# A change to a kernel

A Trainium2 kernel in raw Bass. Each change is traced through the code before it is run; then its result is given, and at the end why.

## The inputs

From the reference program:

~~~python
D_MODEL = 1024
BATCH = 1
SEQ = 512
DEPTH = 2
DEC_BATCH = 8
DEC_SEQ = 16
PAST_LEN = 512
CHUNK = 64
QBLOCK = 128
N_A = DEPTH // 2
N_B = DEPTH - N_A
H_A = 4
DK_A = D_MODEL // 2 // H_A
DV_A = D_MODEL // H_A
KD_A = H_A * DK_A
VD_A = H_A * DV_A
GATE_RANK = 16
GATE_TAU = 16.0
IN_A = 2 * KD_A + 2 * VD_A + GATE_RANK
H_B = 8
NOPE = 128
ROPE = 64
V_B = D_MODEL // H_B
VD_B = H_B * V_B
Q_LORA = 384
KV_LORA = 256
IN_B = Q_LORA + VD_B
ROPE_BASE = 10000.0
EPS = 1e-6
kernel_name = "yoco_gla_mla_streaming_step"
_drawn_inputs = setup_inputs
def setup_inputs(seed: int = 0) -> dict:
    key = jax.random.key(seed)
    ks = jax.random.split(key, 24)
    f32 = jnp.float32
    def w(k, shape, fan_in):
        return jax.random.normal(k, shape, f32) * (fan_in ** -0.5)
    def g(k, shape):
        return 1.0 + 0.05 * jax.random.normal(k, shape, f32)
    return {
        "x_prompt": jax.random.normal(ks[0], (BATCH, SEQ, D_MODEL), f32),
        "x_sample": jax.random.normal(ks[1], (DEC_BATCH, DEC_SEQ, D_MODEL), f32),
        "state_gla": jax.random.normal(ks[2], (N_A, DEC_BATCH, H_A, DK_A, DV_A), f32),
        "cache_ckv": jax.random.normal(ks[3], (DEC_BATCH, PAST_LEN, KV_LORA), f32),
        "cache_krope": jax.random.normal(ks[4], (DEC_BATCH, PAST_LEN, ROPE), f32),
        "a_norm_pre": g(ks[5], (N_A, D_MODEL)),
        "a_w_in": w(ks[6], (N_A, D_MODEL, IN_A), D_MODEL),
        "a_w_gate2": w(ks[7], (N_A, GATE_RANK, KD_A), GATE_RANK),
        "a_b_gate": 0.1 * jax.random.normal(ks[8], (N_A, KD_A), f32),
        "a_head_norm": g(ks[9], (N_A, VD_A)),
        "a_w_out": w(ks[10], (N_A, VD_A, D_MODEL), VD_A),
        "a_norm_post": g(ks[11], (N_A, D_MODEL)),
        "kv_norm": g(ks[12], (D_MODEL,)),
        "kv_w_down": w(ks[13], (D_MODEL, KV_LORA + ROPE), D_MODEL),
        "kv_latent_norm": g(ks[14], (KV_LORA,)),
        "kv_w_uk": w(ks[15], (KV_LORA, H_B * NOPE), KV_LORA),
        "kv_w_uv": w(ks[16], (KV_LORA, VD_B), KV_LORA),
        "b_norm_pre": g(ks[17], (N_B, D_MODEL)),
        "b_w_in": w(ks[18], (N_B, D_MODEL, IN_B), D_MODEL),
        "b_q_norm": g(ks[19], (N_B, Q_LORA)),
        "b_w_uq": w(ks[20], (N_B, Q_LORA, H_B * (NOPE + ROPE)), Q_LORA),
        "b_w_out": w(ks[21], (N_B, VD_B, D_MODEL), VD_B),
        "b_norm_post": g(ks[22], (N_B, D_MODEL)),
    }
def setup_inputs(seed=0):
    import zlib
    import numpy as np
    out = dict(_drawn_inputs(seed))
    spreads = {}
    factors = {}
    for name, (base, spread) in spreads.items():
        noise = np.random.default_rng([zlib.crc32(name.encode()), seed]).standard_normal(out[name].shape)
        drawn = base * np.exp(spread * noise) if base else spread * noise
        out[name] = __import__('jax').numpy.asarray(drawn.astype(out[name].dtype))
    for name, factor in factors.items():
        out[name] = (out[name] * factor).astype(out[name].dtype)
    return out
~~~

## The kernel

This version passes the check below. Parts that the changes do not touch are left out, as marked.

~~~python
import concourse.bass as bass
from concourse import mybir
from contextlib import ExitStack
P = 128
D = 1024
KD = D // P
SEQ = 512
SB, SL = 8, 16
PAST = 512
NP = SEQ // P
NT = NP + 1
TOK = NT * P
HALF = TOK // 2
HA, DK, DV = 4, 128, 256
RANK = 16
HB, NOPE, ROPE, VB = 8, 128, 64, 128
RH = ROPE // 2
QL, KL = 384, 256
KQ, KC = QL // P, KL // P
EPS = 1e-6
NEG = -float(2 ** 120)
SCALE = (NOPE + ROPE) ** -0.5
PIECE = 1024
SPLIT = 512
NSTAGE = 4
NWIDE = 8
KEYS = PAST + SL
NKEYS = 3
FIRST_KEY = PAST - KEYS // 2
NBANK = 8
VG = DV + RANK
KRQ = ROPE + QL
WARM = 6
Z_ORDER = (0, HA, 2, 3, 1)
EARLY_GATE = 2
EARLY_TILES = 3
def columns(sizes):
    out, at = {}, 0
    for name, n in sizes:
        out[name] = (at, at + n)
        at += n
    return out, at
CONST, NCONST = columns((("ident", P), ("mask_p", P), ("mask_s", P), ("parity", 2), ("cos", NT * RH), ("sin", NT * RH)))
CONST_R, NCONST_R = columns((("cum_p", P + 2), ("cum_s", P + 2)))
def slabs():
    def halves(w, base, gain):
        return [[(w, k, k + 4, base, 256, gain)] for k in (0, 4)]
    def nope(h):
        return ("b_w_uq", 0, KQ, h * (NOPE + ROPE), NOPE, "b_q_norm"), ("kv_w_uk", 0, KC, h * NOPE, NOPE, None)
    def head(h):
        return *nope(h), ("w_ukT", h, h + 1, 0, KL, None)
    out = {"v0g": [[("v0g", 2 * j, 2 * j + 2, 0, VG, None)] for j in range(KD // 2)]}
    for h in range(HA):
        qk = [[("a_w_in", 0, KD, h * DK, DK, None)], [("a_w_in", 0, KD, (HA + h) * DK, DK, None)]]
# ... lines 55 to 74 left out
SLABS = slabs()
SLAB_NO = {name: n for n, name in enumerate(name for name in SLABS if name != "krq")}
SLAB_AT = {name: n % 2 for name, n in SLAB_NO.items()}
HALF_AT = {name: 0 for name in SLABS}
SLAB_AT["v0g"], SLAB_AT["krq"] = 3, 4
PITCH = {name: {"v0g": 2 * VG, "krq": 2 * KRQ}.get(name, PIECE) for name in SLABS}
# ... lines 81 to 86 left out
def halves_of(name):
    return {(SLAB_AT[name], HALF_AT[name] + i) for i in range(1 if name[0] in ("uvn", "hd") else 2)}
def slabs_before():
    held, out = {}, {}
    for name in SLABS:
        out[name] = list(dict.fromkeys(held[at] for at in sorted(halves_of(name)) if at in held))
        held.update((at, name) for at in halves_of(name))
    return out
BEFORE = slabs_before()
def steps():
    out = []
    def load(name):
        out.extend(("piece", name, j) for j in range(len(SLABS[name])))
    for k in range(KD):
        out += [("xk", k)]
        if k % 2 == 0:
            out += [("piece", "v0g", k // 2)]
        out += [("vx", k)]
    load(("g", 0))
    out += [("xn", t) for t in range(NT)]
    out += [("rq",), ("rr",), ("const",), ("piece", ("qk", 0), 0), ("gf",), ("gfh",), ("gfl",), ("plo", ("qk", 0), 0), ("vg", 0), ("gw",)]
    out += [("vg", 1), ("vg", 2), ("g0", 0), ("g0", 1), ("g0", 2), ("glT",), ("g0x", 0), ("g0x", 1), ("piece", ("qk", 0), 1)]
    out += [("z", u) for u in Z_ORDER] + [("g0x", 2), ("qp", 0), ("plo", ("qk", 0), 1)]
    out += [("ln", 0), ("lg", 0), ("ln", HA), ("lg", HA), ("ln", 2), ("lg", 2), ("lgh", 0), ("lgh", HA), ("ln", 3), ("lg", 3), ("ln", 1), ("lgh", 2), ("lg", 1), ("lgh", 3)]
    out += [("g0", 3), ("lgh", 1), ("g0", 4), ("c", 0), ("em",), ("e", 0), ("q", 0), ("qlo", 0), ("piece", ("qk", 1), 0), ("k", 0), ("klo", 0)]
    out += [("c", 1), ("kT", 0), ("c", 2), ("c", 3)]
    out += [("lds", 0)]
    for h in range(HA):
        last = h + 1 == HA
# ... lines 116 to 119 left out
        out += [("sc", h)]
        if not h:
            out += [("vo",), ("U", h), ("sclo", h), ("Slo", h), ("stp", h), ("piece", ("qk", 1), 1), ("qp", 1)]
        else:
            out += [("U", h), ("sclo", h), ("Slo", h), ("stp", h)] if last else [("sclo", h), ("U", h), ("Slo", h), ("stp", h)]
            out += [("gl", t) for t in range(EARLY_GATE)] if last else []
            load(("wo", "A", 0) if last else ("qk", h + 1))
            out += [] if last else [("gt", h), ("gts", h)]
        if last:
# ... lines 129 to 140 left out
def project_out(out, load, ph):
# ... lines 142 to 156 left out
    for t in range(NT + 4):
# ... lines 158 to 167 left out
        if t > NT:
            out += [("piece", "krq", t - NT - 1)]
        if 0 <= t - 4 < NT:
            out += [("lc", t - 4)]
def latent_layer(out, load):
    out += [("piece", "krq", 3), ("lcn",)]
    out += [("krq", t) for t in range(2)]
    load(("gb", 3))
    out += [("krq", t) for t in range(2, NT)] + [("kr",), ("cn",), ("och",), ("qs",)]
    load(("gb", 2))
    out += [("gb", 3, 0), ("cT", 0), ("cT", 1), ("gb", 3, 1), ("cT", 2), ("cT", 3)]
    load("uqr")
    out += [("gb", 2, 0), ("cT", 4)] + [("qT", t) for t in range(NT)] + [("gb", 2, 1)]
    out += [("qr", 0)]
    load(("gb", 1))
    out += [("qr", 1), ("qr", 2), ("qrT", 0), ("gb", 1, 0), ("qrT", 1), ("qr", 3), ("qrT", 2), ("qr", 4)]
    load(("gb", 0))
    out += [("gb", 1, 1), ("qrT", 3)]
    load(("uvn", 0))
    load(("uvn", 1))
    out += [("gb", 0, 0), ("qrT", 4), ("gb", 0, 1)]
    load(("hd", 0))
    load(("hd", 1))
    out += [("vh", 0, t) for t in range(NP)] + [("vh", 1, 0), ("vh", 1, 1)]
    load(("hd", 2))
    out += [("qn", 0), ("kh", 0), ("vh", 1, 2), ("vh", 1, 3), ("qabs", 0)]
    load(("hd", 3))
    prompt_heads(out, load)
    samples(out, load)
def prompt_heads(out, load):
    for h in range(-1, HB):
        if h >= 0:
            out += [("T", h, 0), ("T", h, 1)]
        if h == HB - 1:
            out += [("Oh", h - 1), ("zr", 1), ("ct", 2), ("ss", 1)]
        else:
            out += [("S", h + 1, 0), ("S", h + 1, 1), ("N", h + 1, 0), ("N", h + 1, 1)]
        if h + 2 < HB:
            out += [("qn", h + 2), ("kh", h + 2)]
        if h == 5:
            out += [("zr", 0), ("cr", 0), ("ot", 0), ("cr", 1), ("ot", 1)]
        if h == 6:
            out += [("cr", 2), ("ot", 2), ("ss", 0)]
        if h >= 0:
            out += [("O", h)] + [("Oh", h)] * (h < 6)
        if h + 2 < HB:
            out += [("qabs", h + 2)] if h != -1 else []
        if h == 0:
            out[out.index(("T", 0, 1)) + 1:out.index(("T", 0, 1)) + 1] = [("qabs", 1)]
        if 0 <= h < 4:
            load(("hd", h + 4))
        if h in (4, 5):
            out += [("ct", h - 4)]
def samples(out, load):
    for b in range(SB):
        out += [("st", b)] + [("zr", b + 2)] * (b + 2 < SB)
        if b + 3 < SB:
            out += [("cr", b + 3), ("ot", b + 3), ("ct", b + 3)]
        if b == 0:
            out += [("Oh", HB - 1)]
        if b + 2 < SB:
            out += [("ss", b + 2)]
        if b > SB - 3:
            out += [("y0", b - SB + 2)]
        if b:
            out += [("cx", b - 1)]
        out += [("sv", b), ("cs", b)]
        if b in (2, 4):
            out += [("piece", ("wo", "B", 0), b // 2 - 1)]
        elif b in (5, 6):
            out += [("piece", "uv", b - 5)]
        elif b == 7:
            load(("wo", "B", 1))
    out += [("ldk",), ("y0", 2), ("cx", SB - 1), ("y0", 3)]
PARTS = {
    "const": ("sp", "pool"), "piece": ("sp", "pool", "act", "dve"), "lds": ("sp",), "sts": ("sp",), "stp": ("sp",), "ldr": ("sp",),
    "och": ("sp",), "y0": ("pe", "act", "dve"), "oy": ("sp",), "keep": ("sp",), "ldk": ("sp",), "yt": ("pe", "act", "dve"), "rz": ("dve",), "oz": ("sp",), "sum": ("pool",), "xk": ("act", "dve"), "xn": ("act",), "vx": ("pe",), "rq": ("pool",), "rr": ("pool",), "plo": ("dve",), "g0x": ("act", "dve"), "gw": ("act", "dve"),
    "gf": ("dve",), "gfh": ("act",), "vo": ("act",), "gfl": ("dve",), "vg": ("act", "dve"), "glT": ("pe", "act"), "g0": ("pe", "act", "dve"), "em": ("act",), "xT": ("pe", "act", "dve"),
    "z": ("pe", "dve", "act"), "ln": ("act",), "lg": ("dve",), "lgh": ("act", "dve"), "qp": ("pe",), "rs": ("act",), "c": ("pe", "act"), "e": ("act",),
    "q": ("dve", "act"), "k": ("pe", "dve", "act"), "qlo": ("dve",), "klo": ("dve",),
    "v": ("pe", "act", "dve"), "vs": ("pe", "act", "dve"), "kT": ("pe", "act", "dve"), "sc": ("pe", "dve", "act"),
    "sclo": ("dve",), "gt": ("pe", "act", "dve"), "gts": ("pe", "act", "dve"), "U": ("pe", "dve", "act"),
    "Slo": ("dve",), "os": ("pe", "act", "pool", "dve"), "o": ("pe", "act", "pool", "dve"), "Us": ("pe", "dve"), "Ux": ("act",),
    "oT": ("pe", "act", "dve"), "y": ("pe", "act", "dve"), "ys": ("pe", "act", "dve"), "r": ("pool", "dve"),
    "rx": ("pool", "dve"), "lc": ("pe", "act", "dve"), "lcn": ("pool", "dve"), "gl": ("pe", "act", "dve"),
    "cn": ("act",), "cT": ("pe", "act", "dve"), "krq": ("pe", "act", "dve"), "kr": ("dve",),
    "qs": ("pool", "act"), "gb": ("pe", "act", "dve"),
    "qT": ("pe", "act", "dve"), "qr": ("pe", "dve"), "qrT": ("pe", "act", "dve"), "qn": ("pe", "act", "dve"),
    "N": ("dve",), "Oh": ("act", "dve"), "cx": ("pe", "act", "dve"), "soh": ("act", "dve"), "kh": ("pe", "act", "dve"), "vh": ("pe", "act", "dve"), "qabs": ("pe", "act", "dve"),
    "S": ("pe", "dve", "act"), "T": ("pe", "act", "dve"), "O": ("pe", "dve"), "ct": ("sp", "act", "dve"),
    "cr": ("sp", "act", "pool"), "ss": ("pe", "dve", "act"), "cs": ("sp",), "ot": ("pool",), "zr": ("pool",),
    "st": ("pe", "act"), "sv": ("pe", "dve"), "so": ("pe", "dve"),
}
def parts(step):
    if step == ("rx", NT - 1):
        return ("pool", "act")
    if step == ("c", 0):
        return ("pe",)
    if step == ("qp", 1):
        return ("pe", "act")
    if step in APART:
        return ("sp", "act")
    if step[0] == "g0" and step[1] < EARLY_TILES:
        return ("pe",)
    if step[0] == "piece" and not any(w[5] for w in SLABS[step[1]][step[2]]):
        return ("sp", "act", "dve")
    return PARTS[step[0]]
LAST_READER = {k: [e for e in p if e in ("act", "dve")][-1] for k, p in PARTS.items() if "pe" in p and len(p) > 1}
LAST_READER.update({k: "dve" for k in ("k", "sc", "U")})
LAST_READER["S"] = LAST_READER["ss"] = "act"
LAST_READER["vg"] = LAST_READER["Us"] = "dve"
STEPS = steps()
assert len(set(STEPS)) == len(STEPS)
STAGED = [s for s in STEPS if s[0] in ("piece", "ct", "cr", "cs")]
STAGED_NO = {s: n for n, s in enumerate(STAGED)}
FIRST_WIDE = STAGED_NO["cr", 2]
def share_stages():
    at, held, mine, old = 0, {}, [], []
    for n in range(len(STAGED)):
        ring = NWIDE if n >= FIRST_WIDE and STAGED[n][0] != "piece" else NSTAGE
        at = min(range(ring), key=lambda i: held.get(i, -1))
        mine.append(at)
        old.append(held.get(at))
        held[at] = n
    return mine, old
STAGE_OF, STAGE_OLD = share_stages()
def next_loads():
    out, at = {}, -1
    for n in range(len(STAGED)):
        if n < NSTAGE or n in FIRST_WEIGHTS or n == NEXT_WEIGHTS:
            continue
        old = STAGE_OLD[n] if STAGE_OLD[n] is not None else FIRST_WIDE - 2
        at = max(at, old)
        out.setdefault(at, []).append(n)
    return {n: out.get(n, []) for n in range(len(STAGED))}
STAGE_NEXT = {}
APART = [("piece", ("qk", 0), j) for j in range(2)]
def low_step(step):
    return ("plo", *step[1:]) if step in APART else step
FIRST_WEIGHTS = [STAGED_NO["piece", ("g", 0), j] for j in range(2)]
NEXT_WEIGHTS = STAGED_NO["piece", ("qk", 0), 0]
STAGE_NEXT.update(next_loads())
assert [s[1:] for s in STAGED if s[0] == "piece"] == [(name, j) for name, pieces in SLABS.items() for j in range(len(pieces))]
def stage_counts():
    count, out = [0] * NWIDE, []
    for n, step in enumerate(STAGED):
        windows = SLABS[step[1]][step[2]] if step[0] == "piece" else [("cache", 0, 1)]
        for w, k0, k1, *_ in windows:
            count[STAGE_OF[n]] += 16 * (k1 - k0 if w == "uq_rope" else 1)
        out.append(count[STAGE_OF[n]])
    return out
STAGE_COUNT = stage_counts()
def count_parts():
    at = {e: {} for e in ("pe", "act", "dve", "pool")}
    for s in STEPS:
        for e in at.keys() & set(parts(s)):
            at[e][s] = len(at[e]) + 1
    return at
AT = count_parts()
def read_out(step):
    if step == ("qp", 1):
        return "act", *step
    if step[0] == "g0" and step[1] < EARLY_TILES:
        return "dve", "g0x", step[1]
    if step[0] in ("qp", "z"):
        return "dve", {"qp": "q", "z": "lg"}[step[0]], *step[1:]
    if step == ("c", 0):
        return "act", "e", 0
    return LAST_READER[step[0]], *step
BANKED = [("vg", i) for i in range(3)] + [s for s in STEPS if "pe" in PARTS[s[0]] and s[0] != "vx"]
ONE_BANK = ("z", "g0", "gl", "vs", "gts", "lc", "qT", "kh", "vh", "qabs", "O", "sv", "cx", "y0", "ys", "yt", "krq", "os", "qr")
FIRST_BANKS = {("vg", 0): (0, 1), ("vg", 1): (2, 3), ("vg", 2): (4,), ("g0", 0): (5,), ("g0", 1): (6,), ("g0", 2): (7,), ("glT",): (0, 1),
               ("z", 0): (0,), ("z", HA): (1,), ("z", 2): (2,), ("z", 3): (3,), ("z", 1): (6,), ("qp", 0): (4, 5), ("g0", 3): (7,), ("g0", 4): (0,),
               ("c", 0): (2, 3), ("k", 0): (6, 7), ("c", 1): (0, 1), ("c", 2): (2, 3), ("kT", 0): (4, 5), ("c", 3): (6, 7)}
def bank_numbers():
    at, held, numbers, earlier = FIRST_BANKS["c", 3][-1] + 1, {}, {}, {}
    for s in BANKED:
# ... lines 345 to 352 left out
        mine = [(at + i) % NBANK for i in range(1 if one else 2)]
        numbers[s], at = mine, at + len(mine)
        earlier[s] = list(dict.fromkeys(held[m] for m in mine if m in held))
        held.update((m, s) for m in mine)
    return numbers, earlier
BANK_NO, BANK_BEFORE = bank_numbers()
USERS = {"v0g": ("vx", KD - 1), "kvc": ("lc", NT - 1), "krq": ("krq", NT - 1), "uqr": ("qr", NT - 1), "uv": ("so",)}
for _h in range(HA):
    USERS["qk", _h] = ("k", _h)
    if _h:
        USERS["v", _h] = ("vs", _h)
    USERS["g", _h] = ("g0", NT - 1) if not _h else ("gts", _h) if _h + 1 < HA else ("gl", NT - 1)
for _ph in "AB":
    for _s in range(4):
# ... lines 367 to 369 left out
for _h in range(HB):
    USERS["hd", _h] = ("qabs", _h)
for _g in range(2):
    USERS["uvn", _g] = ("vh", _g, NP - 1)
STAT = {}
for _name, _n in [(("x",), NT), (("r",), NT), (("rr",), NT), (("rrm",), NT), (("rrh",), NT), (("rh",), NT)] + [(("x1", t), 1) for t in range(NT)] \
        + [(("o", h), NT) for h in range(HA)] + [(("y", ph, t), 4) for ph in "AB" for t in range(NT)] \
        + [(("yr", ph, t), 1) for ph in "AB" for t in range(NT)] + [(("lat",), NT), (("qa",), NT)] \
        + [(("S", h, u), 2) for h in range(HB) for u in range(2)] + [(("ss", b), 2) for b in range(SB)]:
    STAT[_name] = (sum(b - a for a, b in STAT.values()), sum(b - a for a, b in STAT.values()) + _n)
NSTAT = max(b for _, b in STAT.values())
UNITS = ((3, 0), (2, 1))
C_TILES = ((0, 3), (3, 2))
KEY_UNITS = ((0, 3), (1, 2))
def program(nc, dram, outs):
    fp32, fp32r = mybir.dt.float32, mybir.dt.float32r
    ALU, ACT, AX = mybir.AluOpType, mybir.ActivationFunctionType, mybir.AxisListType
    MUL, ADD, SUB = ALU.mult, ALU.add, ALU.subtract
    (y_prompt, y_sample, st_prompt, st_sample, ckv_prompt, krope_prompt, ckv_sample, krope_sample) = outs
    kept = nc.dram_tensor("kept_rows", (P, NT, D), fp32, kind="Internal").ap()
# ... lines 390 to 397 left out
    with ctx:
        def sem(name):
            return ctx.enter_context(nc.semaphore(name))
        place = [-(-nc.sbuf_base // 64) * 64]
        def sb(name, shape, dt=fp32):
            size = 2 if dt == mybir.dt.bfloat16 else 4
            for n in shape[1:]:
                size *= n
            at = place[0]
            place[0] += -(-size // 32) * 32
            assert place[0] <= nc.sbuf_usable_end, (name, place[0], nc.sbuf_usable_end)
            return nc.alloc_sbuf_tensor_at(name, shape, dt, offset=at)
        def pair(name, shape):
            return sb(name + "_hi", shape, fp32r), sb(name + "_lo", shape, fp32r)
        def raw(ap):
            return ap.bitcast(fp32)
        def over(ap, n):
            return ap.unsqueeze(2).to_broadcast([ap.shape[0], ap.shape[1], n])
        def times(ap, n):
            return ap.unsqueeze(1).to_broadcast([ap.shape[0], n, ap.shape[1]])
# ... lines 418 to 533 left out
        def put(at, name, shape, dt=fp32):
            place[0] = at
            return sb(name, shape, dt)
# ... lines 537 to 539 left out
        sT_hi = [put((block_at[4], block_at[4] + 2 * wide, block_at[0])[i], f"sT_hi{i}", [P, KC, KEYS], fp32r) for i in range(NKEYS)]
        sT_lo = [put((block_at[4] + wide, block_at[4] + 3 * wide, block_at[0] + wide)[i], f"sT_lo{i}", [P, KC, KEYS], fp32r) for i in range(NKEYS)]
# ... lines 542 to 555 left out
        pb = [ctx.enter_context(nc.psum_tensor(f"bank{i}", [P, 2, 512], fp32)) for i in range(NBANK // 2)]
        def cst(name, p=P):
            a, b = CONST[name]
            return const[0:p, a:b]
        def cst_r(name, p=P):
            a, b = CONST_R[name]
            return const_r[0:p, a:b]
        ident = cst("ident")
        def rotary_to(t, p):
            return qS[p, :, t * P:(t + 1) * P] if t < NP else qS_s[p, :, :, :].rearrange("p b h n -> p h b n")
        def rotary_from(row, t):
            v = row[0:ROPE, :].rearrange("p (h n) -> p h n", n=P)
            return v if t < NP else v.rearrange("p h (b n) -> p h b n", n=SL)
        next_raw = rows[:, 3, D - TOK:D]
        def first_gate(t):
            return rows[:, t // 3, (t % 3 + 1) * DV:(t % 3 + 2) * DV]
        def first_cum(a, m):
            return banks(("c", 0))[0][:, a, 0:m * (P + 2)].rearrange("p (t n) -> p t n", n=P + 2)
        def late_gate(t):
            return Em[:, t * DV:(t + 1) * DV] if t < EARLY_GATE else th[:, (t - EARLY_GATE) * DV:(t - EARLY_GATE + 1) * DV]
        def latent_to(i, t):
            return cT[i][:, :, t * P:(t + 1) * P] if t < NP else cT_s[i][:, :, :]
        def values_to(g, i, t):
            return vN[:, 4:HB, i, t, :] if g == 0 else vN[:, 0:4, i, t, :]
        def by_stream(x, h):
            return x.rearrange("p k b (h n) -> p k b h n", n=SL)[:, :, :, h, :]
        def S1(name, src=None, t=None):
            a, b = STAT[name]
            src = stat if src is None else src
            return src[:, a:b] if t is None else src[:, a + t:a + t + 1]
# ... lines 586 to 593 left out
        def after(eng, who, *step):
            eng.wait_ge(done[who], AT[who][step])
        def banks(step):
            at = BANK_NO[step]
            b = pb[at[0] // 2][:, at[0] % 2:at[0] % 2 + len(at), :]
            return b, b.rearrange("p a n -> p (a n)")
        def before_bank(eng, step):
            for old in BANK_BEFORE[step]:
                after(eng, *read_out(old))
            return banks(step)
        def weights(name):
            at = HALF_AT[name] * PIECE
            return [x[:, at:] for x in slab[SLAB_AT[name]]]
        def value(h):
            return vN[:, (h + 4) % HB, :, :, :]
        def spot(n, i):
            _kind, name, j = STAGED[n]
            _w, k0, k1, _c0, cols, _g = SLABS[name][j][i]
            if name == "krq":
                wide = sum(w[4] for w in SLABS[name][j])
                at = sum(w[4] for w in SLABS[name][j][:i])
                return stage[STAGE_OF[n]][:, 0:(k1 - k0) * wide].rearrange("p (k n) -> p k n", n=wide)[:, :, at:at + cols]
            at = sum((w[2] - w[1]) * w[4] for w in SLABS[name][j][:i])
            return stage[STAGE_OF[n]][:, at:at + (k1 - k0) * cols].rearrange("p (k n) -> p k n", n=cols)
        def staged_as(kind, step):
            x = stage[STAGE_OF[STAGED_NO[step]]]
            if kind == "cr":
                return x[:, 0:PAST]
            return x[:, :].rearrange("p (k n) -> p k n", n=PAST if kind == "ct" else KL)
        def used(name, j):
            return sum((w[2] - w[1]) * w[4] for w in SLABS[name][j])
        block = ctx.enter_context(nc.Block())
        @block.sync
        def _(sp):
            def load_stage(n):
                step = STAGED[n]
                if STAGE_OLD[n] is None and n >= NSTAGE:
                    after(sp, "pe", "kh", HB - 1)
                    after(sp, "pe", "vh", 1, NP - 1)
                    if STAGE_OF[n] >= NSTAGE + 2:
                        after(sp, "pe", "S", HB - 1, 1)
                        after(sp, "pe", "qabs", HB - 1)
                elif STAGE_OLD[n] is not None and STAGED[STAGE_OLD[n]][0] == "cs":
                    after(sp, "pe", "sv", STAGED[STAGE_OLD[n]][1])
                elif STAGE_OLD[n] is not None:
                    old = STAGED[STAGE_OLD[n]]
                    after(sp, parts(old)[-1] if old not in APART else "dve", *low_step(old))
                if step[0] != "piece":
                    b, m = step[1], PAST if step[0] == "cr" else KC * PAST
                    source = {"ct": "ckvT", "cr": "kropeT", "cs": "cache_ckv"}[step[0]]
                    from_ = dram[source][b]
                    if step[0] == "ct":
                        from_ = from_.rearrange("p k n -> p (k n)")
                    to = stage[STAGE_OF[n]][:, 0:m]
                    if step[0] == "cs":
                        from_, to = from_.rearrange("(s p) n -> p s n", p=P), to.rearrange("p (s n) -> p s n", n=KL)
                    sp.dma_start(to, from_).then_inc(stage_in[STAGE_OF[n]], 16)
                    return
                _kind, name, j = step
                for i, (w, k0, k1, c0, cols, _g) in enumerate(SLABS[name][j]):
                    to = spot(n, i)
                    if w == "uq_rope":
# ... lines 656 to 661 left out
            def load_x(k):
                sp.dma_start(x_raw[:, k, :], dram["xT"][:, k, :]).then_inc(x_in[k], 16)
# ... lines 664 to 681 left out
            for step in STEPS:
                if "sp" not in parts(step):
                    continue
                kind = step[0]
# ... lines 686 to 717 left out
                elif kind == "ldk":
                    after(sp, "pe", "sv", SB - 1)
                    sp.wait_ge(kept_out, 16 * NT)
                    sp.dma_start(xB[:, :, :], kept).then_inc(rest_in, 16)
# ... lines 722 to 745 left out
        def _(pool):
            own = [0]
            def link(ins):
                own[0] += 1
                ins.then_inc(pool_own, 1)
                pool.wait_ge(pool_own, own[0])
            def rms(name, width, count, factor=1.0):
                s, r = S1(name), S1(name, stat2)
                link(pool.tensor_scalar(r, s, 1.0 / width, EPS, MUL, ADD))
                if factor == 1.0:
                    return pool.tensor_tensor(r, r, minus_half[:, 0:count], ALU.pow)
                link(pool.tensor_tensor(r, r, minus_half[:, 0:count], ALU.pow))
                return pool.tensor_scalar(r, r, factor, None, MUL)
# ... lines 759 to 763 left out
            for step in STEPS:
# ... lines 765 to 767 left out
                if kind == "piece":
# ... lines 769 to 774 left out
                    pool.wait_ge(stage_in[STAGE_OF[n]], STAGE_COUNT[n])
                    pool.wait_ge(gains_in, 16 * (len(gain) - 1))
                    for i, (w, k0, k1, c0, cols, g) in enumerate(SLABS[name][j]):
                        if g:
# ... lines 779 to 860 left out
            def copy(out, in_):
                return act.activation(out, in_, ACT.Copy)
# ... lines 863 to 1097 left out
        def _(dve):
            own = [0]
            def link(ins):
                own[0] += 1
                ins.then_inc(dve_own, 1)
                dve.wait_ge(dve_own, own[0])
            def tt(out, a, b, op):
                return dve.tensor_tensor(out, a, b, op)
            def low(lo, full, hi):
                return dve.tensor_tensor(lo, full, raw(hi), SUB)
            def split_parity():
                for own, v in zip(v_own, vv):
                    ins = tt(own[:, :, :], times(raw(v[:, NP, :]), 2), over(cst("parity"), DV), MUL)
                return ins
            def rotate(out, src, tables, scratch):
                cos, sin = tables
                m = src.shape[1]
                t1, t2 = (scratch[:, i * m * RH:(i + 1) * m * RH].rearrange("p (m n) -> p m n", n=RH) for i in range(2))
                a, b = src[:, :, 0:RH], src[:, :, RH:ROPE]
                tt(t1, a, cos, MUL)
                link(tt(t2, b, sin, MUL))
                link(tt(out[:, :, 0:RH], t1, t2, SUB))
                tt(t1, b, cos, MUL)
                link(tt(t2, a, sin, MUL))
                return tt(out[:, :, RH:ROPE], t1, t2, ADD)
            dve.wait_ge(first_gain_in, 16)
            for step in STEPS:
# ... lines 1125 to 1260 left out
                elif kind == "y0":
                    t = step[1]
                    dve.wait_ge(post_in, 48)
                    if t > 1:
                        after(dve, "pool", "ot", SB - 1)
                        after(dve, "pe", "sv", SB - 1)
                    last = tt(y_rows[:, t, 0:256], bank[:, 0, 0:256], post[:, 0:256], MUL)
                elif kind in ("y", "ys"):
# ... lines 1269 to 1301 left out
                elif kind == "cT":
                    t = step[1]
                    c = slice(t * P, (t + 1) * P)
                    low(latent_to(1, t), bank[:, 0, 0:KL].rearrange("p (k n) -> p k n", n=P), latent_to(0, t))
                    low(krL[0:ROPE, c], bank[0:ROPE, 1, 0:P], krS[0:ROPE, c])
                    last = low(krL[ROPE:P, c], bank[0:ROPE, 1, 0:P], krS[0:ROPE, c])
                elif kind == "krq":
                    t = step[1]
# ... lines 1310 to 1313 left out
                elif kind == "qT":
                    t = step[1]
                    c = slice(t * P, (t + 1) * P)
                    last = low(qlT[1][:, :, c], bank[:, 0, 0:QL].rearrange("p (k n) -> p k n", n=P), qlT[0][:, :, c])
                elif kind == "gb":
                    _, s, j = step
# ... lines 1320 to 1331 left out
                    last = rotate(qrn[t % 2][:, :].rearrange("p (h n) -> p h n", n=ROPE), v, tables, rtmp)
                elif kind == "qrT":
                    t = step[1]
                    last = low(rotary_to(t, slice(ROPE, P)), rotary_from(row, t), rotary_to(t, slice(0, ROPE)))
                elif kind == "qn":
                    hi, lo = (x[:, :].rearrange("p (a n) -> p a n", a=2) for x in qN)
                    last = low(lo, bank[:, :, 0:HALF], hi)
                elif kind == "kh":
                    last = low(kN[1][:, :], bank[:, 0, :], kN[0][:, :])
                elif kind == "vh":
                    _, g, t = step
                    last = dve.scalar_tensor_tensor(values_to(g, 1, t), bank[:, 0, :].rearrange("p (h n) -> p h n", n=VB), 0.5, raw(values_to(g, 0, t)), MUL, SUB)
                elif kind == "qabs":
                    hi, lo = (by_stream(x[:, :, :, :], step[1]) for x in qab)
                    last = low(lo, bank[:, 0, 0:KL].rearrange("p (k b n) -> p k b n", k=KC, n=SL), hi)
                elif kind == "ct":
                    b = step[1]
                    last = low(sT_lo[b % NKEYS][:, :, 0:PAST], staged_as("ct", step), sT_hi[b % NKEYS][:, :, 0:PAST])
                elif kind == "S":
                    _, h, u = step
                    i0, i1 = UNITS[u]
                    apart = 512 + (i1 - i0) * P
                    link(dve.memset(row[0:P // 2, i0 * P:i0 * P + 2 * apart].rearrange("p (j n) -> p j n", n=apart)[:, :, P // 2:P], NEG))
                    for j, i in enumerate(UNITS[u]):
                        last = dve.reduce_max(S1(("S", h, u), stat2, j), bank[:, j, 0:(i + 1) * P], AX.X, negate=True)
                elif kind == "T":
                    last = low(pT[step[2]][1][:, :], row[:, 0:TOK], pT[step[2]][0][:, :])
                elif kind == "N":
                    _, h, u = step
                    after(dve, "act", "S", h, u)
                    r = S1(("S", h, u), stat2)
                    link(dve.reciprocal(r, S1(("S", h, u))))
                    for j, (i, c0) in enumerate(zip(UNITS[u], (0, UNITS[u][0] + 1))):
                        v = prob[u][:, c0:c0 + i + 1, :]
                        last = dve.tensor_scalar(v, v, r[:, j:j + 1], None, MUL)
                elif kind == "O":
                    v = gateT[:, step[1], 0:SEQ]
                    last = tt(v, bank[:, 0, :], v, MUL)
                elif kind == "Oh":
                    h = step[1]
                    last = low(oT_lo[:, h, 0:SEQ], gateT[:, h, 0:SEQ], qS[:, h, :])
                elif kind == "ss":
                    b = step[1]
                    last = dve.reduce_max(S1(("ss", b), stat2, 0), row[:, FIRST_KEY:FIRST_KEY + KEYS], AX.X, negate=True)
                elif kind == "sv":
                    b = step[1]
                    after(dve, "act", "ss", b)
                    r = S1(("ss", b), stat2, 1)
                    link(tt(r, S1(("ss", b), t=0), S1(("ss", b), t=1), ADD))
                    link(dve.reciprocal(r, r))
                    last = dve.tensor_scalar(ctxn[:, :], bank[:, 0, 0:KL], r, 0.5, MUL, MUL)
                elif kind == "cx":
                    last = low(qab[1][:, :, step[1], :], bank[:, 0, 0:KL].rearrange("p (k n) -> p k n", n=P), qab[0][:, :, step[1], :])
                elif kind == "so":
                    v = gateT[:, :, SEQ:TOK]
                    last = tt(v, row.rearrange("p (h n) -> p h n", n=P), v, MUL)
                elif kind == "soh":
                    last = low(oT_lo[:, :, SEQ:TOK], gateT[:, :, SEQ:TOK], oS_s[:, :, :])
                last.then_inc(done["dve"], 1)
                dve.wait_ge(done["dve"], AT["dve"][step])
        @block.tensor
        def _(pe):
            def mm3(out, a, b, first, last):
                pe.matmul(out, a[0], b[0], start=first, stop=False)
                pe.matmul(out, a[0], b[1], start=False, stop=False)
                return pe.matmul(out, a[1], b[0], start=False, stop=last)
            def cut(pair_, *idx):
                return tuple(x[idx] for x in pair_)
            A_ = slice(None)
            def natural(row, name, tiles, cols, kts, src):
                w = [x[:, :].rearrange("p (j m) -> p j m", m=PIECE)[:, :, 0:4 * cols].rearrange("p j (k n) -> p j k n", n=cols) for x in weights(name)]
                for i, t in enumerate(tiles):
                    if name[0] == "wo" and name[1] == "A":
                        after(pe, "dve", "oT", t)
                    for k in range(kts):
                        if t == tiles[0] and k % 4 == 0:
                            after(pe, "dve", "piece", name, k // 4)
                        if not src and (t, k) == (NP, 0):
                            after(pe, "dve", "soh")
                        last = mm3(row[:, i * 256:i * 256 + cols], cut(src, A_, k, slice(t * P, (t + 1) * P)) if src else outT(k, t),
                                   cut(w, A_, k // 4, k % 4), k == 0, k == kts - 1)
                return last
            def outT(k, t):
                return qS[:, k, t * P:(t + 1) * P] if t < NP else oS_s[:, k, :], oT_lo[:, k, t * P:(t + 1) * P]
            def ready(name):
                after(pe, "dve", "piece", name, len(SLABS[name]) - 1)
            pe.wait_ge(own_set, 1)
            for _i in range(WARM):
                pe.matmul(pb[2][:, 1, 0:2 * P], q_own[:, 0:SB // 2, :], q_own[:, :, :].rearrange("p b n -> p (b n)"), start=True, stop=True)
            for step in STEPS:
                if "pe" not in parts(step):
                    continue
                kind = step[0]
                bank, row = before_bank(pe, step) if step in BANK_NO else (None, None)
                if kind in ("xT", "oT"):
                    t = step[-1]
                    if kind == "oT":
                        after(pe, "dve", *(("gl", t) if t >= EARLY_GATE else ("o", HA - 1)))
                    else:
                        after(pe, parts(("rx", t))[-1], "rx", t)
                    for k in range(KD):
                        last = pe.transpose(row[:, k * P:(k + 1) * P], rows[:, t, k * P:(k + 1) * P], ident)
                elif kind == "vx":
                    k = step[1]
                    after(pe, "dve", "xk", k)
                    after(pe, "dve", "piece", "v0g", k // 2)
                    w = [x[:, k * VG:(k + 1) * VG] for x in weights("v0g")]
                    for t in range(NT):
# ... lines 1440 to 1470 left out
                elif kind in ("qp", "k"):
                    h = step[1]
                    after(pe, "dve", *low_step(("piece", ("qk", h), 0 if kind == "qp" else 1)))
                    off = 0 if kind == "qp" else PIECE
                    w = [x[:, off:off + KD * DK].rearrange("p (k n) -> p k n", n=DK) for x in weights(("qk", h))]
                    for a in range(2):
                        for k in range(KD):
# ... lines 1478 to 1499 left out
                elif kind == "Us":
                    _, h, j = step
                    after(pe, "dve", *(("vs", h) if h else ("vg", 2)))
                    after(pe, "dve", "kT", h)
                    if not h:
                        pe.wait_ge(done["act"], AT["act"][("vo",)])
                    for n, (x, y) in enumerate(((0, 0), (0, 1), (1, 0))):
# ... lines 1507 to 1548 left out
                elif kind == "krq":
                    t = step[1]
                    w = [x[:, 0:KD * KRQ].rearrange("p (k n) -> p k n", n=KRQ) for x in weights("krq")]
                    for k in range(KD):
                        if t == 0 and k % 2 == 0:
                            after(pe, "dve", "piece", "krq", k // 2)
                        last = mm3(bank[:, 0, 0:KRQ], cut(hat, A_, k, slice(t * P, (t + 1) * P)), cut(w, A_, k), k == 0, k == KD - 1)
                elif kind == "qT":
# ... lines 1557 to 1575 left out
                elif kind == "qrT":
                    t = step[1]
                    after(pe, "dve", "qr", t)
                    for h in range(HB):
                        last = pe.transpose(row[0:ROPE, h * P:(h + 1) * P], qrn[t % 2][:, h * ROPE:(h + 1) * ROPE], ident)
                elif kind == "qn":
                    h = step[1]
                    ready(("hd", h))
                    w = [x[:, 0:KQ * NOPE].rearrange("p (k n) -> p k n", n=NOPE) for x in weights(("hd", h))]
                    for a in range(2):
                        for k in range(KQ):
                            last = mm3(bank[:, a, 0:HALF], cut(w, A_, k), cut(qlT, A_, k, slice(a * HALF, (a + 1) * HALF)), k == 0, k == KQ - 1)
                elif kind == "kh":
                    h = step[1]
                    w = [x[:, KQ * NOPE:(KQ + KC) * NOPE].rearrange("p (k n) -> p k n", n=P) for x in weights(("hd", h))]
                    for c in range(KC):
                        last = mm3(bank[:, 0, :], cut(w, A_, c), cut(cT, A_, c, slice(0, SEQ)), c == 0, c == KC - 1)
                elif kind == "vh":
                    _, g, t = step
                    ready(("uvn", g))
                    after(pe, "dve", "cT", t)
                    w = [x[:, 0:PIECE].rearrange("p (k n) -> p k n", n=4 * VB) for x in weights(("uvn", g))]
                    for c in range(KC):
                        last = mm3(bank[:, 0, :], cut(cT, A_, c, slice(t * P, (t + 1) * P)), cut(w, A_, c), c == 0, c == KC - 1)
                elif kind == "qabs":
                    h = step[1]
                    after(pe, "dve", "qn", h)
                    for c in range(KC):
                        at = (KQ + KC + c) * P
                        last = mm3(bank[:, 0, c * P:(c + 1) * P], cut(weights(("hd", h)), A_, slice(at, at + P)), cut(qN, A_, slice(SEQ, TOK)), True, True)
                elif kind == "S":
                    _, h, u = step
                    after(pe, "dve", "qn", h)
                    after(pe, "dve", "kh", h)
                    after(pe, "dve", "qrT", NT - 1)
                    for j, i in enumerate(UNITS[u]):
# ... lines 1612 to 1617 left out
                    _, h, u = step
                    after(pe, "dve", "N", h, 1)
                    for n, (s, i) in enumerate((s, i) for s in KEY_UNITS[u] for i in range(s, NP)):
                        v = [x for x in range(2) if i in UNITS[x]][0]
                        at = s + (0 if UNITS[v][0] == i else UNITS[v][0] + 1)
                        last = pe.transpose(row[:, n * P:(n + 1) * P], prob[v][:, at, :], ident)
                elif kind == "O":
                    h = step[1]
                    after(pe, "dve", "T", h, 1)
                    after(pe, "dve", "vh", h // 4, NP - 1)
                    for s, u, at in ((s, u, n * (NP - KEY_UNITS[u][0]) * P) for u in range(2) for n, s in enumerate(KEY_UNITS[u])):
                        last = mm3(bank[:, 0, s * P:SEQ], (value(h)[:, 0, s, :], value(h)[:, 1, s, :]),
                                   cut(pT[u], A_, slice(at, at + (NP - s) * P)), s == 0, (u, s) == (1, KEY_UNITS[1][-1]))
                elif kind == "ss":
                    b = step[1]
                    after(pe, "dve", "ct", b)
                    after(pe, "pool", "ot", b)
                    after(pe, "dve", "qabs", HB - 1)
                    q = qS_s[:, b, :, :].rearrange("p h n -> p (h n)")
                    for half in range(2):
                        c0 = half * (KEYS // 2)
                        keys = slice(c0, c0 + KEYS // 2)
                        o = row[:, FIRST_KEY + c0:FIRST_KEY + c0 + KEYS // 2]
                        for c in range(KC):
                            mm3(o, cut(qab, A_, c, b), cut((sT_hi[b % NKEYS], sT_lo[b % NKEYS]), A_, c, keys), c == 0, False)
                        pe.matmul(o, q, skS[b % NKEYS][:, keys], start=False, stop=False)
                        last = pe.matmul(o, q, skL[b % NKEYS][:, keys], start=False, stop=True)
                elif kind == "st":
                    b = step[1]
                    after(pe, "act", "ss", b)
                    for s in range(NT):
                        last = pe.transpose(row[:, s * P:(s + 1) * P], sprob[b % 2][:, s, :], ident)
                elif kind == "sv":
# ... lines 1651 to 1655 left out
                    for s in range(NT):
                        x = staged_as("cs", ("cs", b))[:, s, :] if s < NT - 1 else cn_s[:, :]
                        last = pe.matmul(bank[:, 0, 0:KL], spT[:, s * P:(s + 1) * P], x, start=s == 0, stop=s == NT - 1)
                elif kind == "cx":
# ... lines 1660 to 1662 left out
                elif kind == "so":
                    ready("uv")
                    after(pe, "dve", "cx", SB - 1)
                    w = [x[:, :].rearrange("p (k n) -> p k n", n=HB * VB) for x in weights("uv")]
                    for h in range(HB):
# ... lines 1668 to 1671 left out
_INS = ["x_prompt", "x_sample", "state_gla", "cache_ckv", "cache_krope", "a_norm_pre", "a_w_in", "a_w_gate2", "a_b_gate",
        "a_head_norm", "a_w_out", "a_norm_post", "kv_norm", "kv_w_down", "kv_latent_norm", "kv_w_uk", "kv_w_uv",
        "b_norm_pre", "b_w_in", "b_q_norm", "b_w_uq", "b_w_out", "b_norm_post"]
_GAINS = ["a_norm_pre", "a_head_norm", "kv_norm", "b_norm_pre", "b_q_norm"]
_OUTS = [(1, SEQ, D), (SB, SL, D), (1, 1, HA, DK, DV), (1, SB, HA, DK, DV), (1, SEQ, KL), (1, SEQ, ROPE), (SB, SL, KL), (SB, SL, ROPE)]
def constants():
    import numpy as np
    i = np.arange(P)
    before = (i[:, None] <= i[None, :]).astype(np.float32)
# ... lines 1681 to 1687 left out
    cum_s[:, :P] = before * same * tau
    pos = np.concatenate([np.arange(SEQ), PAST + np.arange(P) % SL]).astype(np.float32)
    inv = np.power(np.float32(10000.0), -np.arange(RH, dtype=np.float32) / np.float32(RH)).astype(np.float32)
    ang = (pos[:, None] * inv[None, :]).reshape(NT, P, RH).transpose(1, 0, 2).reshape(P, NT * RH)
# ... lines 1692 to 1694 left out
def kernel(**inputs):
# ... lines 1696 to 1715 left out
    data["gate3"][64:64 + RANK] = g2
    data["ckvT"] = _np.ascontiguousarray(data["cache_ckv"].reshape(SB, PAST, KC, P).transpose(0, 3, 2, 1))
    data["kropeT"] = _np.ascontiguousarray(_np.tile(data["cache_krope"].transpose(0, 2, 1), (1, 2, 1)))
    data["w_ukT"] = _np.ascontiguousarray(data["kv_w_uk"].reshape(KL, HB, NOPE).transpose(2, 1, 0))
    for name, a in data.items():
        arrays[f"in_{name}_dram"] = a
        dram[name] = nc.dram_tensor(f"in_{name}_dram", a.shape, _mybir.dt.from_np(a.dtype), kind="ExternalInput").ap()
    outs = [nc.dram_tensor(f"out_{i}_dram", shape, _mybir.dt.float32, kind="ExternalOutput").ap() for i, shape in enumerate(_OUTS)]
    program(nc, dram, outs)
    r = _run(nc, [arrays], core_ids=[0])
    return tuple(r.results[0][f"out_{i}_dram"] for i in range(len(_OUTS)))
~~~

## The check

Each version is built for the chip and then run in the instruction-level simulator with its race detector on. The run must end, and the outputs must be finite and agree with the reference within bounds. A version can fail by a data race, a semaphore race, a deadlock, NaN or inf, wrong values, a read of memory that it has not written, or a refusal by the build. The simulator fills memory that was never written with NaN and refuses most reads of bytes that still belong to an earlier tile.

## Change 1, to the kernel above

~~~diff
--- before.py
+++ after.py
@@ -190,43 +190,50 @@
     load(("hd", 1))
     out += [("vh", 0, t) for t in range(NP)] + [("vh", 1, 0), ("vh", 1, 1)]
     load(("hd", 2))
-    out += [("qn", 0), ("kh", 0), ("vh", 1, 2), ("vh", 1, 3), ("qabs", 0)]
-    load(("hd", 3))
+    out += [("qn", 0), ("kh", 0), ("vh", 1, 2)]
     prompt_heads(out, load)
     samples(out, load)
 def prompt_heads(out, load):
     for h in range(-1, HB):
         if h >= 0:
             out += [("T", h, 0), ("T", h, 1)]
-        if h == HB - 1:
-            out += [("Oh", h - 1), ("zr", 1), ("ct", 2), ("ss", 1)]
-        else:
-            out += [("S", h + 1, 0), ("S", h + 1, 1), ("N", h + 1, 0), ("N", h + 1, 1)]
+        if 0 <= h < 4:
+            out += [("piece", ("hd", h + 4), 0)]
+        elif 4 <= h < 6:
+            out += [("ct", h - 4)]
+        if h + 1 < HB:
+            out += [("S", h + 1, 0), ("S", h + 1, 1), ("N", h + 1, 0), ("N", h + 1, 1), ("qabs", h + 1)]
         if h + 2 < HB:
             out += [("qn", h + 2), ("kh", h + 2)]
-        if h == 5:
+        if h == -1:
+            out += [("vh", 1, 3)]
+            load(("hd", 3))
+        elif h == 5:
             out += [("zr", 0), ("cr", 0), ("ot", 0), ("cr", 1), ("ot", 1)]
-        if h == 6:
-            out += [("cr", 2), ("ot", 2), ("ss", 0)]
-        if h >= 0:
-            out += [("O", h)] + [("Oh", h)] * (h < 6)
-        if h + 2 < HB:
-            out += [("qabs", h + 2)] if h != -1 else []
-        if h == 0:
-            out[out.index(("T", 0, 1)) + 1:out.index(("T", 0, 1)) + 1] = [("qabs", 1)]
+        elif h == 6:
+            out += [("cr", 2), ("ss", 0)]
+        if 0 <= h < HB - 1:
+            out += [("O", h), ("Oh", h)]
         if 0 <= h < 4:
-            load(("hd", h + 4))
-        if h in (4, 5):
-            out += [("ct", h - 4)]
+            out += [("plo", ("hd", h + 4), 0)]
+        elif 4 <= h < 6:
+            out += [("cl", h - 4)]
+        elif h == 6:
+            out += [("ot", 2)]
+    out += [("zr", 1), ("ct", 2), ("cl", 2), ("ss", 1)]
 def samples(out, load):
     for b in range(SB):
+        if b == 0:
+            out += [("O", HB - 1)]
         out += [("st", b)] + [("zr", b + 2)] * (b + 2 < SB)
         if b + 3 < SB:
-            out += [("cr", b + 3), ("ot", b + 3), ("ct", b + 3)]
+            out += [("ot", b + 3), ("cr", b + 3), ("ct", b + 3)]
+        if b + 2 < SB:
+            out += [("ss", b + 2)]
+        if b + 3 < SB:
+            out += [("cl", b + 3)]
         if b == 0:
             out += [("Oh", HB - 1)]
-        if b + 2 < SB:
-            out += [("ss", b + 2)]
         if b > SB - 3:
             out += [("y0", b - SB + 2)]
         if b:
@@ -254,7 +261,7 @@
     "qs": ("pool", "act"), "gb": ("pe", "act", "dve"),
     "qT": ("pe", "act", "dve"), "qr": ("pe", "dve"), "qrT": ("pe", "act", "dve"), "qn": ("pe", "act", "dve"),
     "N": ("dve",), "Oh": ("act", "dve"), "cx": ("pe", "act", "dve"), "soh": ("act", "dve"), "kh": ("pe", "act", "dve"), "vh": ("pe", "act", "dve"), "qabs": ("pe", "act", "dve"),
-    "S": ("pe", "dve", "act"), "T": ("pe", "act", "dve"), "O": ("pe", "dve"), "ct": ("sp", "act", "dve"),
+    "S": ("pe", "dve", "act"), "T": ("pe", "act", "dve"), "O": ("pe", "dve"), "ct": ("sp", "act"), "cl": ("dve",),
     "cr": ("sp", "act", "pool"), "ss": ("pe", "dve", "act"), "cs": ("sp",), "ot": ("pool",), "zr": ("pool",),
     "st": ("pe", "act"), "sv": ("pe", "dve"), "so": ("pe", "dve"),
 }
@@ -266,7 +273,7 @@
     if step == ("qp", 1):
         return ("pe", "act")
     if step in APART:
-        return ("sp", "act")
+        return ("sp", "pool", "act") if step[1][0] == "hd" else ("sp", "act")
     if step[0] == "g0" and step[1] < EARLY_TILES:
         return ("pe",)
     if step[0] == "piece" and not any(w[5] for w in SLABS[step[1]][step[2]]):
@@ -301,9 +308,9 @@
         out.setdefault(at, []).append(n)
     return {n: out.get(n, []) for n in range(len(STAGED))}
 STAGE_NEXT = {}
-APART = [("piece", ("qk", 0), j) for j in range(2)]
+APART = [("piece", ("qk", 0), j) for j in range(2)] + [("piece", ("hd", h), 0) for h in range(4, HB)]
 def low_step(step):
-    return ("plo", *step[1:]) if step in APART else step
+    return ("plo", *step[1:]) if step in APART else ("cl", step[1]) if step[0] == "ct" else step
 FIRST_WEIGHTS = [STAGED_NO["piece", ("g", 0), j] for j in range(2)]
 NEXT_WEIGHTS = STAGED_NO["piece", ("qk", 0), 0]
 STAGE_NEXT.update(next_loads())
@@ -637,7 +644,7 @@
                     after(sp, "pe", "sv", STAGED[STAGE_OLD[n]][1])
                 elif STAGE_OLD[n] is not None:
                     old = STAGED[STAGE_OLD[n]]
-                    after(sp, parts(old)[-1] if old not in APART else "dve", *low_step(old))
+                    after(sp, parts(old)[-1] if low_step(old) == old else "dve", *low_step(old))
                 if step[0] != "piece":
                     b, m = step[1], PAST if step[0] == "cr" else KC * PAST
                     source = {"ct": "ckvT", "cr": "kropeT", "cs": "cache_ckv"}[step[0]]
@@ -1344,9 +1351,10 @@
                 elif kind == "qabs":
                     hi, lo = (by_stream(x[:, :, :, :], step[1]) for x in qab)
                     last = low(lo, bank[:, 0, 0:KL].rearrange("p (k b n) -> p k b n", k=KC, n=SL), hi)
-                elif kind == "ct":
+                elif kind == "cl":
                     b = step[1]
-                    last = low(sT_lo[b % NKEYS][:, :, 0:PAST], staged_as("ct", step), sT_hi[b % NKEYS][:, :, 0:PAST])
+                    after(dve, "act", "ct", b)
+                    last = low(sT_lo[b % NKEYS][:, :, 0:PAST], staged_as("ct", ("ct", b)), sT_hi[b % NKEYS][:, :, 0:PAST])
                 elif kind == "S":
                     _, h, u = step
                     i0, i1 = UNITS[u]
@@ -1414,7 +1422,7 @@
             def outT(k, t):
                 return qS[:, k, t * P:(t + 1) * P] if t < NP else oS_s[:, k, :], oT_lo[:, k, t * P:(t + 1) * P]
             def ready(name):
-                after(pe, "dve", "piece", name, len(SLABS[name]) - 1)
+                after(pe, "dve", *low_step(("piece", name, len(SLABS[name]) - 1)))
             pe.wait_ge(own_set, 1)
             for _i in range(WARM):
                 pe.matmul(pb[2][:, 1, 0:2 * P], q_own[:, 0:SB // 2, :], q_own[:, :, :].rearrange("p b n -> p (b n)"), start=True, stop=True)
@@ -1630,8 +1638,9 @@
                                    cut(pT[u], A_, slice(at, at + (NP - s) * P)), s == 0, (u, s) == (1, KEY_UNITS[1][-1]))
                 elif kind == "ss":
                     b = step[1]
-                    after(pe, "dve", "ct", b)
+                    after(pe, "dve", "cl", b)
                     after(pe, "pool", "ot", b)
+                    after(pe, "pool", "cr", b)
                     after(pe, "dve", "qabs", HB - 1)
                     q = qS_s[:, b, :, :].rearrange("p h n -> p (h n)")
                     for half in range(2):
~~~

### Trace

1. Hunks in order.
- `latent_layer`: `("qabs", 0)`, `("vh", 1, 3)` and `hd 3` leave their old place.
- `prompt_heads`: piece `hd h+4` and `ct 0/1` go to the start of an iteration; `qabs h+1` follows `N h+1`; `Oh 6` moves to h=6; low parts become `plo`/`cl`; `ot 2` follows `O 6`; `cl 2` is added after `ct 2`.
- `samples`: `O 7` moves here; `ot b+3` precedes `cr b+3`; `ss b+2` precedes `cl b+3`.
- `PARTS`, `parts`, `APART`, `low_step`: `ct` loses dve, `cl` is dve, and `hd 4..7` are split with pool kept.
- `load_stage`: the reuse wait follows `low_step`.
- Vector: branch `cl` with a wait on act `ct`.
- Tensor: `ready` uses `low_step`; `ss` waits for `cl` and pool `cr`.

2. Is every step produced once, and do the asserts hold? `qabs h+1` for h=-1..6 gives 0..7. `qn`/`kh`: 0 outside, then 1..7. `vh 1`: 0, 1, 2, 3. `O`: 0..6, then 7 in `samples`. `Oh`: 0..6, then 7. `ct` and `cl`: 0, 1, 2, then 3..7 each. `cr` and `ot`: 0, 1, 2, 3..7. `ss`: 0, 1, 2..7. `zr`: 0, 1, 2..7. Pieces: hd 2, hd 3 at h=-1, hd 4..7 at h=0..3, the `SLABS` order. Both asserts hold.

3. `qN` and `kN` are single buffers. Can `qn h+2` overwrite what `qabs h+1` still reads? PE order at h=0 is T 0, S 1, qabs 1, qn 2, kh 2, O 0. The readers of `qn 2`'s bank must have that PE output, and PE matmuls complete in program order per the Trainium skill's TensorE page. So S 1 and qabs 1 have finished reading `qN` before its rewrite. At h=-1: qn 0, S 0, qabs 0, qn 1. At h=6: S 7, qabs 7, no further `qn`. The new order closes this directly.

4. Weight halves. `USERS["hd", h] = ("qabs", h)`. Piece hd 4 stands at h=0 and qabs 0 at h=-1; hd 5 at h=1 and qabs 1 at h=0; hd 7 at h=3 and qabs 3 at h=2. Users precede their successor in `STEPS`. `vh 1 3` precedes hd 3, so a wait on `("vh", g, NP - 1)` for a half of `uvn 1` also looks backwards.

5. Does PE read a low half before `plo` writes it? `qn h` calls `ready(("hd", h))`, now `after(pe, "dve", "plo", ("hd", h), 0)` for h≥4. `plo hd 4` stands after O 0, and qn 4 is reached at h=2. `kh` and `qabs` follow `qn` on PE. hd 0..3 keep `("piece", ...)`, still a dve step because `parts` falls to `PARTS["piece"]`. Gains: `nope` gives `b_q_norm`, so pool must scale; `("sp", "pool", "act") if step[1][0] == "hd"` keeps it. The pool-to-act wait and the body of `plo` are left out; nothing is guessed about them.

6. Stage ring. Around the end the order is hd4, hd5, hd6, hd7, ct0, ct1, cr0, cr1, cr2=m. The four-slot ring gives ct0 the slot of hd4, ct1 of hd5, cr0 of hd6, cr1 of hd7. Reload waits are dve `plo` for each. `low_step(("ct", b))` is `("cl", b)`, which differs from the old step, so "dve" is chosen: cs 0 takes ct0's slot and waits for `cl 0`; cr 4 takes ct1's and waits for `cl 1`; ct 4 takes cr0's and waits for pool `cr 0`. The stage is not overwritten before the low part has read it.

7. Can sp block itself? `FIRST_WIDE - 2` was cr 1 and is now cr 0. At that sp step cr2, ct2, cr3, ct3 load into slots 4, 5, 6, 7. cr2 and ct2 wait for kh 7, which stands just before in h=5. cr3 and ct3 wait for S 7 1 and qabs 7, which are in h=6. Until then the other engines need loads only up to cr 1, issued at hd7, and cr 2, issued before cr3's waits. T 6, S 7 and qabs 7 use none of the later loads. cs 0's `cl 0` is in h=4 and `cl 1` in h=5. No cycle. In the middle, cr 6 takes slot 7 from ct 3 and waits for `cl 3`; between ct 3 and cl 3 only ss 2 intervenes, needing cl 2, cr 2, ot 2. No cycle there either.

8. `cl` correctness: it reads `sT_hi`, so the act write must have landed: `after(dve, "act", "ct", b)`. It reads `staged_as("ct", ("ct", b))`, a key present in `STAGED_NO`; act had read the same stage. It writes `sT_lo[b % 3]`, last read by PE in ss b-3. For cl 3, dve has already done its own ss 0, which needed PE's ss 0; likewise cl 7 after ss 4. The shapes are the former ones, with fp32 SBUF operands on VectorE. PE sees it through `after(pe, "dve", "cl", b)`.

9. Pool order. Previously ot b came after cr b, so `after(pe, "pool", "ot", b)` covered both. From b=3, ot is first, so `skL` would be uncovered; the new `after(pe, "pool", "cr", b)` closes that. Can ot 3 overwrite tails still read by ss 0? Its own wait is left out. zr 2 stands before it on pool, but its wait is left out too, so no ordering is claimed from that. Does `y0` for t>1 lose cr 7? It waits for `sv` 7; PE's sv 7 follows ss 7, which waited for pool cr 7. `ldk` is covered the same way.

10. PE waits against order: ss 0 (h=6) needs cl 0, cr 0, ot 0, qabs 7, all earlier. ss 1 needs cl 1. ss 2 at b=0 needs cl 2 from after the loop over h, and cr 2 and ot 2 from h=6. O 7 needs T 7 1 and vh 1 3, both earlier. Bank waits are regenerated from `STEPS`; the readers of O, ss and qabs are dve, act and dve in their own steps, so each reader precedes its bank's reuse.

11. `pT`: T 7 is rewritten after O 6 on PE, and O 7 runs before any other T. `Oh 6` at h=6 writes `qS[:, 6, :]`, whose reader S 6 was at h=5, and `oT_lo[:, 6]`. `Oh 7` writes `qS[:, 7, :]` after S 7. What `oT_lo` and the `sT` blocks overlay is left out. ct 0 moves ahead of S 5, qabs 5 and O 4, ct 1 ahead of S 6 and O 5, and no printed line shows an alias with those. This remains a residual risk.

12. No fault follows from the printed lines. The riskiest new access is PE's ss reading `skL` and `sT_lo` after the reorder, closed by `after(pe, "pool", "cr", b)` and `after(pe, "dve", "cl", b)`. Next is stage reuse, closed by `low_step(old)`. The doubt left is in the unprinted bodies of `plo`, `ot` and act `ct`. The forecast is a pass.

Verdict before the run: it passes the check (chance of passing: 80 in 100).

### Result

The version passed the check. It also gave the right result on a Trainium2 chip.

## Why change 1 passed

A near version failed with a data race:

~~~text
RaceCondition: Single-core race (core 0)
READ(skL0_160) without proper synchronization with prior op WRITE(skL0_160) which is Pool instruction #136, but this READ is only synchronized with Pool instructions through #135.
Prior Instruction I-825 :  PL TensorTensor wait:S[scalar_done]>=303 out=[dt.float32r@skL0_160_set:[[528, 128], [1, 512]]] in=[dt.float32@stage6_163_set:[[1024, 128], [1, 512]], dt.float32@skS0_157_set:[[528, 128], [1, 512]]] op=AluOpType.subtract  update:S[gpsimd_done]++1
[cut]
~~~

From that version to this one:

~~~diff
--- before.py
+++ after.py
@@ -1641,4 +1641,5 @@
                     after(pe, "dve", "cl", b)
                     after(pe, "pool", "ot", b)
+                    after(pe, "pool", "cr", b)
                     after(pe, "dve", "qabs", HB - 1)
                     q = qS_s[:, b, :, :].rearrange("p h n -> p (h n)")
~~~

Hunk 1 turns `("cr", b + 3), ("ot", b + 3)` into `("ot", b + 3), ("cr", b + 3)`, and puts `("cr", 2)` before `("ot", 2)` with `ss 0` and `O 6` between. In the old kernel every `cr b` preceded its `ot b` on Pool, so `after(pe, "pool", "ot", b)` waited for a count that already included `cr b`. From b = 3 the `ot` count is one below the `cr` count, while `ss b` on the TensorEngine reads both `skS[b % NKEYS]` and `skL[b % NKEYS]`. The added `after(pe, "pool", "cr", b)` waits for the later count.

The near version lacks only that line. Its message names Pool #136, the subtract from `stage6` and `skS0` into `skL0`, and a read synchronized only through #135. By `share_stages`, slot 6 first goes to `cr 3`, and 3 % 3 = 0. So the pair is likely Pool `cr 3` and PE `ss 3`, with #135 being `ot 3`; the message names buffers but not steps.

The deciding rule comes from the code: `wait_ge` on `AT[who][step]` covers only steps counted up to that one. The message confirms it. The other split, `ct` into `ct` and `cl`, is held by `after(dve, "act", "ct", b)` and `after(pe, "dve", "cl", b)`. Removing either was not run.

The trace in hindsight. The forecast was right. Step 9 decided it: it saw that `ot` alone no longer covers `skL` from b = 3, and named the line whose absence produced the near version's race. The slot walk in steps 6 and 7 recounts correctly, `cr 3` in slot 6 included, and agrees with `stage6` in the message. Steps 5, 9, 11 and 12 left doubts on unprinted lines: the `plo` body, the wait inside `ot`, act `ct`, and what `oT_lo` and the `sT` blocks overlay. The simulator pass settles these for the simulator; the reported chip run shows a right result there, without proving each ordering.

To carry over. When two steps of one engine swap places and a consumer waits on only one of them by count, check that the awaited step is still the later one, that a wait for the other is added, or that another of the consumer's waits already covers the other.
